# A change to a kernel

A Trainium2 kernel in raw Bass. Each change is traced through the code before it is run; then its result is given, and at the end why.

## The inputs

From the reference program:

~~~python
D_MODEL = 1024
BATCH = 1
SEQ = 256
DEPTH = 2
HEAD_DIM = 64
ATTN_SCALE = HEAD_DIM ** -0.5
ROPE_THETA = 10000.0
Q_BLOCK = 128
NEG_INF = -1e30
NORM_EPS = 1e-6
A_HEADS = D_MODEL // (4 * HEAD_DIM)
A_KV_HEADS = max(1, A_HEADS // 2)
A_WINDOW = 128
B_HEADS = D_MODEL // (4 * HEAD_DIM)
B_KV_HEADS = 1
CMP_STRIDE = 16
CMP_LEN = 2 * CMP_STRIDE
CMP_HIDDEN = 4 * HEAD_DIM
SLC_LEN = 64
SLC_TOPK = 16
NSA_WINDOW = 512
SLC_FORCED_SCORE = 1e9
C_HEAD_DIM = 128
C_HEADS = D_MODEL // (2 * C_HEAD_DIM)
CONV_WIDTH = 4
GDN_CHUNK = 64
D_FF_RAW = -(-8 * D_MODEL // 3)
D_FF = -(-D_FF_RAW // 256) * 256
A_Q = A_HEADS * HEAD_DIM
A_KV = A_KV_HEADS * HEAD_DIM
B_Q = B_HEADS * HEAD_DIM
B_KV = B_KV_HEADS * HEAD_DIM
B_GATES = 3 * B_HEADS
C_QK = C_HEADS * C_HEAD_DIM
MIX_WIDTH = A_Q + B_Q + C_QK
IN_SPLITS = (A_Q, A_KV, A_KV, B_Q, B_KV, B_KV, B_KV, B_KV, B_KV, B_KV, B_GATES, 3 * C_QK, C_QK, C_HEADS, C_HEADS)
IN_WIDTH = sum(IN_SPLITS)
N_HEADS = 16
A_HEADS_2 = 8
def setup_inputs(seed=0):
    out = dict(first_inputs(seed))
    for name, value in second_inputs(seed + 1).items():
        if name != "x":
            out[name + "_2"] = value
    return out
def setup_inputs(seed=0):
    import zlib
    import numpy as np
    out = dict(_drawn_inputs(seed))
    spreads = {}
    factors = {'attn_sinks': 5.828,
     'cmp_pe_k': 8.0,
     'cmp_pe_v': 3.861,
     'idx_k_norm_2': 3.211,
     'ffn_norm_2': 2.752,
     'conv_b_2': 2.769,
     'final_norm_2': 2.835}
    for name, (base, spread) in spreads.items():
        noise = np.random.default_rng([zlib.crc32(name.encode()), seed]).standard_normal(out[name].shape)
        drawn = base * np.exp(spread * noise) if base else spread * noise
        out[name] = jnp.asarray(drawn.astype(out[name].dtype))
    for name, factor in factors.items():
        out[name] = (out[name] * factor).astype(out[name].dtype)
    return out
~~~

## The kernel

This version passes the check below. Parts that the changes do not touch are left out, as marked.

~~~python
import concourse.bass as bass
from concourse import mybir
from contextlib import ExitStack
F32 = mybir.dt.float32
F32R = mybir.dt.float32r
ALU = mybir.AluOpType
ACT = mybir.ActivationFunctionType
AX = mybir.AxisListType
P = 128
S = 256
QT = S // P
D = 1024
KT = D // P
HD = 64
# ... lines 15 to 26 left out
SCALE = HD ** -0.5
# ... lines 28 to 32 left out
NCH = QT * GH
NORM_AHEAD = 3
DEPTH = 3
LEVELS = 7
TAILW = HD + 16
TOKW = 276
GATES, A_COL, B_COL = 256, 268, 272
MOD_COL = 256
BIAS_W = 384
V1 = dict(norm_mix=(0, 8), norm_ffn=(8, 8), ada_b=(16, 48), conv=(64, 48), gnorm=(112, 128), sink=(240, 4),
          a_log=(244, 4), dt=(248, 4), pe_k=(252, 16), pe_v=(268, 16), w2k=(284, 256), w2v=(540, 128))
V1W = 668
# ... lines 45 to 53 stand in the diff
        self.eng, self.sem, self.n = eng, sem, 0
    def mark(self, ins):
        self.n += 1
        ins.then_inc(self.sem, 1)
    def wait(self):
        self.eng.wait_ge(self.sem, self.n)
    def __call__(self, ins):
        self.mark(ins)
        self.wait()
def hybrid_then_mixture(nc, xT, c, vec1, vec2, consts, dist, table, ada, w_mix, w_tok, w_cmp, w_out, w_gu, w_dn,
                        even_in, even_tail, odd_in, w_o2, w_up2, w_dn2, y, bias_dram,
                        bias_wide):
    phases = {}
    halves = []
# ... lines 68 to 70 left out
    KINDS = dict(columns=((2, 4), (1, 2, 3, 4)), tokens=((1, 3), (2, 3)), rows=((1, 3), (2, 3)),
                 down=((1, 2), (2,)), tail=((1,), (1,)), compress=((), ()))
    def phase(name, kinds, size=HALF):
        ph = phases[name] = dict(n0=count["chunk"], e0=count["event"], t0=count["tile"], u0=len(halves), chunks=len(kinds),
                                 at=[], kinds=kinds, tile_event=[])
        for j, kind in enumerate(kinds):
# ... lines 77 to 81 left out
            halves.extend((n, part, size, e + end) for part, end in enumerate(ends))
# ... lines 83 to 92 left out
        for _ in range(n):
# ... lines 94 to 141 left out
    with ctx:
# ... lines 143 to 149 left out
        mix = sb("mix", [P, KT, S])
# ... lines 151 to 184 left out
        mix_lo = split_part("mix_lo", "mix", 0, KT, S)
# ... lines 186 to 193 left out
        def view(at, *shape):
            size = 1
            for n in shape:
                size *= n
            flat = arena[:, at:at + size]
            if len(shape) == 1:
                return flat
            if len(shape) == 2:
                return flat.rearrange("p (a b) -> p a b", a=shape[0])
            return flat.rearrange("p (a b c) -> p a b c", a=shape[0], b=shape[1])
# ... lines 204 to 210 left out
        qd = view(4608, GH, GD)
        kd = view(5120, GH, GD)
        act_T = view(0, FT, S)
        cv = view(FT * S, 2, 2, S)
        kbqT = view(6656, NCH, 2, GD)
# ... lines 216 to 225 stand in the diff
        T1 = view(17408, NCH, HD)
        U = view(3072, NCH, GD)
        wT = view(512, GH, P)
        st = view(12800, GH, GD)
        z = view(19456, QT, GH * GD)
# ... lines 231 to 237 left out
        rot = view(14336, 7, S)
# ... lines 239 to 253 left out
        rel = mix[:, :, :].rearrange("p (a s) n -> p a s n", a=2)
        lg_even = view(19008, DEPTH, NG * S).rearrange("p a (s n) -> p a s n", s=NG)
        score, selm, work = view(22080, QT, S), view(22592, QT, S), sg
        bank = ctx.enter_context(nc.psum_tensor("bank", [P, 8, 512], F32))
        late_squares = mix[:, :, :].rearrange("p (a b) n -> p a (b n)", a=4)
# ... lines 259 to 267 left out
        def const(name):
            at, n = CN[name]
            return cn[:, at:at + n]
        ident = const("ident")
        upper = const("upper")
        def over(ap, n):
            return ap.rearrange("p (a m) -> p a m", a=1).to_broadcast([ap.shape[0], n, ap.shape[1]])
# ... lines 275 to 285 left out
        gemm_ready = sem("gemm_ready")
        gemm_freed = sem("gemm_freed")
# ... lines 288 to 347 left out
        mb_ready = sem("mb_ready")
        t1_ready = sem("t1_ready")
        t1_copied = sem("t1_copied")
        dx_ready = sem("dx_ready")
        x_upd = sem("x_upd")
# ... lines 353 to 359 left out
        z_scaled = sem("z_scaled")
# ... lines 361 to 381 left out
        pool_chain = sem("pool_chain")
        units = []
        stages = {}
        def stage(name, us, logits_at=None):
            stages[name] = (len(units), len(units) + len(us))
            for i, U in enumerate(us):
                U["b"] = (i - len(us)) % DEPTH
                U["lg"] = (lg if logits_at is None else logits_at)[:, U["b"]]
# ... lines 390 to 396 stand in the diff
            us = []
            for qt in range(QT):
                qs, w = slice(qt * P, qt * P + P), P * (qt + 1)
                rows = [(0, LO), (1, LO), (0, HI), (1, HI)]
                us.append(dict(
                    q=[rot[r, t, qs] for t, r in rows], k=[rot[r, 2, 0:w] for _, r in rows], w=w,
                    bias=over(const("causal0") if qt == 0 else const("band1"), NG), sink=vec(l, "sink"),
                    pv=[[(0, 1, LO, 0, lambda kt: tokp[:, kt, 0:HD]), (1, 2, HI, 0, lambda kt: tokp[:, kt, 0:HD])],
                        [(2, 3, LO, 1, lambda kt: tokp[:, kt, HD:2 * HD]), (3, 4, HI, 1, lambda kt: tokp[:, kt, HD:2 * HD])]],
                    start=True, end=True, qs=qs, mix_at=0, gate=None))
            heads = [(0, LO), (1, LO), (0, HI), (1, HI)]
            def both(v):
                return [[(0, 2, LO, 0, v), (2, 4, HI, 0, v)]]
            for qt in range(QT):
                qs, w = slice(qt * P, qt * P + P), P * (qt + 1)
                causal = over(const("causal0") if qt == 0 else const("causal1"), NG)
                cm = const("cmp_mask")[:, qt * N_CMP:(qt + 1) * N_CMP]
                cval = const("cmp_valid")[:, qt * N_CMP:(qt + 1) * N_CMP]
                gates = [small[:, 16 * qt + NG * b:16 * qt + NG * b + NG] for b in range(3)]
                us.append(dict(
                    q=[raw[r, 3 + t, qs] for t, r in heads], k=[kcT[r, :] for _, r in heads], w=N_CMP,
                    bias=over(cm, NG), valid=over(cval, NG), sink=None, gate=gates[0],
                    pv=both(lambda kt: vc[:, :]), start=True, end=False, qs=qs, mix_at=2))
                us.append(dict(
                    q=[rot[r, 3 + t, qs] for t, r in heads],
                    k=[rot[r, 5 if r is LO else 6, 0:w] for _, r in heads], w=w,
                    bias=causal, sink=None, gate=gates[1],
                    pv=both(lambda kt: tokp[:, kt, 2 * HD:3 * HD]), start=False, end=False, qs=qs, mix_at=2))
                us.append(dict(
                    q=[rot[r, 3 + t, qs] for t, r in heads],
                    k=[rot[r, 6 if r is LO else 5, 0:w] for _, r in heads], w=w,
# ... lines 428 to 430 left out
        def biased_units(q0, k0, v0, groups, bset, g0, sel, step=2):
            us = []
            for g in range(groups):
                for qt in range(QT):
                    qs, w = slice(qt * P, qt * P + P), P * (qt + 1)
                    rows = [(0, LO), (1, LO), (0, HI), (1, HI)]
# ... lines 437 to 463 left out
        def _(sp):
            sp.dma_start(c_in[:, :], c).then_inc(c_loaded, 16)
            def load(n, src, size):
                if n >= SLOTS:
                    kind, value = chunk_end[n - SLOTS]
                    sp.wait_ge(gemm_ready if kind == "event" else acc_ready, value)
                sp.dma_start(ring[:, n % SLOTS, 0:size], src).then_inc(slot_in[n % SLOTS], 16)
            def load_phase(name, src, per_chunk, size):
                ph = phases[name]
                n0, e0, chunks = ph["n0"], ph["e0"], ph["chunks"]
# ... lines 474 to 476 left out
                if turns > 1:
                    with sp.Fori(0, turns) as i:
                        for j in range(SLOTS):
                            sp.wait_ge(gemm_ready, i * (SLOTS * per_chunk) + e0 + per_chunk * (j + 1))
# ... lines 481 to 550 left out
        def _(pe):
# ... lines 552 to 561 left out
            def split_half(u, cols):
                n, part, size, _ = halves[u]
# ... lines 564 to 583 left out
            def first_tiles(w, src, ready):
                (wh, wl), (xh, xl) = w, src
                for k in range(KT):
# ... lines 587 to 589 left out
                    for m in range(2):
                        cs = slice(m * P, m * P + P)
                        last = three(bank[:, m, 0:S], (wh[:, k, cs], wl[:, k, cs]), (xh[:, k, :], xl[:, k, :]),
                                     k == 0, k == KT - 1)
                        if k == KT - 1:
                            last.then_inc(gemm_ready, 1)
# ... lines 596 to 602 left out
            def columns_chunk(name, nn, j, src, ready=None, first_bank=0, parts=(0, 1)):
                for part in parts:
# ... lines 605 to 614 left out
                    for m in range(2):
# ... lines 616 to 618 left out
                        if u == 1 and m == 0:
# ... lines 620 to 622 left out
                            channel_tile(out, rest, m * P, src, KT // 2, KT // 2).then_inc(gemm_ready, 1)
                            continue
                        channel_tile(out, w, m * P, src).then_inc(gemm_ready, 1)
            def tokens_chunk(name, nn, j, first_bank=0, parts=(0, 1)):
                for part in parts:
# ... lines 628 to 630 left out
                    for qt in range(QT):
# ... lines 632 to 635 left out
                        if part == 1 or qt == QT - 1:
                            last.then_inc(gemm_ready, 1)
# ... lines 638 to 654 left out
            def ada_dots(m):
                chunk_in(ada_at[m])
                w = ring[:, ada_at[m] % SLOTS, :].rearrange("p (k n) -> p k n", k=KT)
                for k in range(KT):
                    rows = slice(32 * (k % 4), 32 * (k % 4) + 32)
# ... lines 660 to 662 left out
            def half_dots(m, half):
# ... lines 664 to 669 left out
                for k in range(KT):
                    rows = slice(32 * (k % 4), 32 * (k % 4) + 32)
# ... lines 672 to 697 left out
                    last = nc.tensor.matmul(bank[:, U["bank"] + s // 2, (s % 2) * S:(s % 2) * S + U["w"]],
                                            U["q"][s], U["k"][s], start=True, stop=True)
# ... lines 700 to 743 left out
                nc.tensor.matmul(bank[:, 4 + t % 2, 0:S], const("rot"), raw[:, t, :], start=True, stop=True)\
# ... lines 745 to 753 left out
            def input_columns(l, ready):
# ... lines 755 to 764 left out
                for part in range(2):
                    u = phases[f"tok{l}"]["u0"] + part
                    half_in(u)
                    for qt in range(QT):
                        last = token_tile(bank[:, qt, 0:TOKW], split_half(u, TOKW), 0, TOKW, src, qt,
                                          KT // 2 * part, KT // 2)
                        if part == 1 or qt == QT - 1:
                            last.then_inc(gemm_ready, 1)
# ... lines 773 to 787 left out
            def mixing(l):
# ... lines 789 to 791 left out
                for kv in range(2):
# ... lines 793 to 795 left out
                    for k in range(CMP_PAIRS):
                        rows = slice(32 * (k % 4), 32 * (k % 4) + 32)
                        last = nc.tensor.matmul(bank[rows, 6, S * kv:S * kv + S], xpe[:, kv, k, :], w[:, k, :],
                                                start=k < 4, stop=k >= CMP_PAIRS - 4, tile_position=(0, 32 * (k % 4)))
                    last.then_inc(gemm_ready, 1)
# ... lines 801 to 807 left out
                for j, srcs in enumerate(lists):
                    group(l, 6 + j, srcs)
                pe.wait_ge(cmp_rows, l + 1)
                for j in range(4):
                    last = nc.tensor.matmul(bank[:, 7, 16 * j:16 * j + N_CMP], cmp_part[:, j * P:j * P + P],
                                            const("pick")[:, 0:N_CMP], start=True, stop=True)
# ... lines 814 to 823 left out
                w2v = vec(l, "w2v").rearrange("p (a n) -> p a n", a=2)
                for ht in range(2):
                    nc.tensor.matmul(bank[:, 6, 0:N_CMP], w2k[:, ht, :], hid[:, 0, ht, :], start=(ht == 0), stop=(ht == 1))
                for ht in range(2):
                    last = nc.tensor.matmul(bank[0:N_CMP, 6, 64:64 + HD], hid[:, 1, ht, :], w2v[:, ht, :],
# ... lines 829 to 850 stand in the diff
                        half_dots(m + lv, 0)
# ... lines 852 to 873 stand in the diff
                        pe.wait_ge(kc_ready, l + 1)
                    if lv == LEVELS - 1:
                        transposes(u0 + lv)
                        break
                    values(u0 + lv)
# ... lines 879 to 882 left out
                pe.wait_ge(x_upd, (l + 1) * 2 * LEVELS)
                for ch in range(NCH):
                    nc.tensor.matmul(bank[:, ch // 4, (ch % 4) * P:(ch % 4) * P + P], XT[:, ch, :], vb[:, ch, :],
                                     start=True, stop=True)
                for i in range(GH):
                    last = nc.tensor.matmul(bank[:, 2, i * P:i * P + P], kbg[:, i, :], XT[:, GH + i, :],
# ... lines 889 to 921 left out
            def out_half(l, half, k0, k1):
# ... lines 923 to 925 left out
                for m in range(2):
                    cs = slice(m * P, m * P + P)
# ... lines 928 to 932 left out
                    if k1 == KT:
                        last.then_inc(gemm_ready, 1)
            def unsplit_chunk(name, n):
# ... lines 936 to 941 left out
                for k in range(KT):
                    pe.wait_ge(unscaled_ready, done + k + 1)
                    for t in (2, 3, 0, 1):
                        if k == 0 and t == 1:
                            pe.wait_ge(gemm_freed, ph["t0"])
                        cs = slice(t % 2 * P, t % 2 * P + P)
                        last = nc.tensor.matmul(bank[:, WIDE_BANK + t, 0:width], w[:, t // 2, k, cs],
                                                unscaled[:, k, 0:width], start=(k == 0), stop=(k == KT - 1))
                        if k == KT - 1:
                            last.then_inc(gemm_ready, 1)
                    if k == 1:
                        norm_sums(n)
            def up(name, n, m_next=None):
                ph = phases[name]
                u0, t0 = ph["u0"], ph["t0"]
                def one(j, split, free):
                    for part in range(2):
# ... lines 959 to 963 left out
                        for m in range(2):
                            if j > 1 or m == 1:
                                pe.wait_ge(gemm_freed, free + 2 * part + m)
                            channel_tile(bank[:, 2 * part + m, 0:S], w, m * P, (hi_T, h_lo)).then_inc(gemm_ready, 1)
# ... lines 968 to 983 left out
            def down(name, done):
                ph = phases[name]
                def part_sum(j, part):
# ... lines 987 to 998 left out
                    last.then_inc(gemm_ready, 1)
# ... lines 1000 to 1047 left out
            def woven_halves(t0, h0):
                def taken(tiles):
                    pe.wait_ge(gemm_freed, t0 + tiles)
                def columns_half(i, j):
                    half_in(h0 + i)
                    w = split_half(h0 + i, CH // 2)
                    for m in range(2):
                        taken(max(j + m - 2, 0))
                        channel_tile(bank[:, WOVEN[(j + m) % 3], 0:S], w, m * P, (hi_T, h_lo)).then_inc(gemm_ready, 1)
                def tokens_half(i, j, part):
                    half_in(h0 + i)
                    w = split_half(h0 + i, CH // 2)
                    for qt in range(QT):
# ... lines 1061 to 1064 left out
                        if part == 1 or qt == QT - 1:
                            last.then_inc(gemm_ready, 1)
                return taken, columns_half, tokens_half
            def out_part(l, half, k0, k1, tiles=(0, 1)):
# ... lines 1069 to 1071 left out
                for m in tiles:
# ... lines 1073 to 1075 left out
                    cs = slice(m * P, m * P + P)
# ... lines 1077 to 1079 left out
                    if k1 == KT:
                        last.then_inc(gemm_ready, 1)
# ... lines 1082 to 1113 left out
            def even_layer(first):
# ... lines 1115 to 1124 left out
                channel_tile(bank[0:TAILW, WOVEN[4 % 3], 0:S], split_half(h0 + 2, TAILW), 0, (hi_T, h_lo), width=TAILW)\
                    .then_inc(gemm_ready, 1)
# ... lines 1127 to 1129 left out
                nc.tensor.matmul(bank[:, 6, 0:S], const("halves"), tmp[:, 0, :], start=True, stop=True)\
# ... lines 1131 to 1209 left out
                first_tiles(split_half(ph["u0"], CH // 2), (hi_T, h_lo), normalised(first))
# ... lines 1211 to 1280 left out
        def _(act):
            ch = Chain(act, act_chain)
            def norm_squares(n, scale=None, shift=None):
# ... lines 1284 to 1288 left out
                for j in range(4):
# ... lines 1290 to 1303 left out
                    if scale is not None:
                        if j == 0 and shift is not None:
                            nc.scalar.activation(unscaled[:, :, S], shift, ACT.Copy).then_inc(unscaled_ready, 1)
# ... lines 1307 to 1326 left out
            def high(u, turn=None, late_now=False):
                if u >= len(halves) or u in unsplit or (u in late and not late_now):
                    return
                n, part, size, _ = halves[u]
# ... lines 1331 to 1333 left out
                if u >= AHEAD:
                    used = halves[u - AHEAD * (2 if u - AHEAD in unsplit else 1)][3]
                    act.wait_ge(gemm_ready, used if turn is None else turn * (4 * SLOTS) + used)
                nc.scalar.activation(w_hi[:, u % AHEAD, 0:size], ring[:, slot, part * size:(part + 1) * size], ACT.Copy)\
                    .then_inc(w_hi_ready, 3 if u + 1 in unsplit else 1)
            def first_high(u, piece):
# ... lines 1340 to 1342 left out
                else:
                    act.wait_ge(slot_in[slot], 16 * (halves[u][0] // SLOTS + 1))
# ... lines 1345 to 1350 left out
            def ada_rows(m):
# ... lines 1352 to 1354 left out
                nc.scalar.activation(acc[:, m % 2, :], bank[:, ada_bank(m), :], ACT.Copy).then_inc(acc_ready, 1)
# ... lines 1356 to 1361 left out
            def take(name, j, dst, src, func=ACT.Copy):
                act.wait_ge(gemm_ready, phases[name]["tile_event"][j])
# ... lines 1364 to 1380 left out
            def take_conv(l, t):
                act.wait_ge(gemm_ready, phases[f"conv{l}"]["tile_event"][t])
# ... lines 1383 to 1404 left out
            def input_columns(l):
# ... lines 1406 to 1441 left out
                nc.scalar.activation(small[:, 128:144], small[:, 128:144], ACT.Sqrt, bias=const("eps")).then_inc(g_fun, 1)
# ... lines 1443 to 1445 left out
                nc.scalar.activation(Dm, Dm, ACT.Exp)
# ... lines 1447 to 1450 left out
            def mixing(l):
                m = ADA_L * l + ADA_FIRST
                u0 = stages[f"hybrid{l}"][0]
                def group(j, dst):
                    act.wait_ge(gt_ready, 15 * l + j + 1)
                    nc.scalar.activation(dst, four(bank[:, (j - 6) % 4, :]), ACT.Copy).then_inc(gt_copied, 1)
                act.wait_ge(gemm_ready, phases[f"cmp{l}"]["e0"] + 2)
                nc.scalar.activation(cmp_part, bank[:, 6, :], ACT.Copy).then_inc(cmp_rows, 1)
# ... lines 1459 to 1467 left out
                                     bank[:, 7, 0:64].rearrange("p (a n) -> p a n", a=4)[:, :, 0:N_CMP], ACT.Silu)\
                    .then_inc(hid_ready, 1)
                exps(u0)
                act.wait_ge(kc_ps_ready, l + 1)
# ... lines 1472 to 1484 stand in the diff
                        break
                    ada_half(m + lv, 0)
                    copy_pt(u0 + lv)
                    ada_half(m + lv, 1)
                    exps(u0 + lv + 1)
                act.wait_ge(u_ready, l + 1)
                for half in range(2):
                    nc.scalar.activation(U[:, 4 * half:4 * half + 4, :], four(bank[:, half, :]), ACT.Copy)
                nc.scalar.activation(wT, four(bank[:, 2, :]), ACT.Copy).then_inc(u_copied, 1)
                late_high(l, 1, 2)
                act.wait_ge(state_ready, l + 1)
                nc.scalar.activation(st, four(bank[:, 3, :]), ACT.Copy).then_inc(state_copied, 1)
                for cc in range(2):
                    act.wait_ge(o_ready, 2 * l + cc + 1)
                    for i in range(GH):
                        at = GH * cc + i
                        ch.mark(nc.scalar.activation(sq_tok[:, at, :], bank[:, 1 + cc, i * P:i * P + P], ACT.Square,
# ... lines 1502 to 1505 left out
                    at = slice(152 + GH * cc, 156 + GH * cc)
                    nc.scalar.activation(small[:, at], small[:, 144 + GH * cc:148 + GH * cc], ACT.Sqrt,
                                         bias=const("eps"), scale=1.0 / GD).then_inc(o_std, 1)
                    if cc == 0:
                        act.wait_ge(o_evac, evacs_before(stages[f"hybrid{l}"][1]))
                        nc.scalar.activation(hi_T[:, 0:4, :], mix[:, 0:4, :], ACT.Copy).then_inc(mix_hi_ready, 1)
                for cc in range(2):
# ... lines 1513 to 1515 left out
                    nc.scalar.activation(hi_T[:, 4:8, cc * P:cc * P + P], four(bank[:, (3, 1)[cc], :]), ACT.Copy)\
# ... lines 1517 to 1521 left out
            def hidden_high(j):
                at = slice(2 * j, 2 * j + 2) if isinstance(j, int) else bass.ds(j * 2, 2)
                nc.scalar.activation(act_hi[:, at, :], act_T[:, at, :], ACT.Copy).then_inc(act_hi_ready, 1)
# ... lines 1525 to 1528 left out
            for a in range(2):
                nc.scalar.activation(tab_rows[:, a, :], bank[0:16, a, 0:BIAS_W], ACT.Copy).then_inc(tab_copied, 1)
# ... lines 1531 to 1539 left out
            for l in range(L1):
# ... lines 1541 to 1556 left out
                def gate_chunk(j, turn=None):
# ... lines 1558 to 1562 left out
                    for b in range(2):
# ... lines 1564 to 1568 left out
                        act.wait_ge(gemm_ready, step + ph["e0"] + 4 * j + 2 * b + 1)
# ... lines 1570 to 1581 left out
            def squares_and_high(l, n):
                u0 = phases[late_norms[l]]["u0"]
                for k in range(KT):
# ... lines 1585 to 1588 left out
                    nc.scalar.activation(hi_T[:, k, :], h[:, k, :], ACT.Copy).then_inc(h_hi_ready, 1)
# ... lines 1590 to 1605 left out
            def mix_high_woven(tiles, units_done):
                act.wait_ge(o_evac, evacs_before(units_done))
                nc.scalar.activation(mix_hi_woven[:, tiles, :], mix[:, tiles, :], ACT.Copy).then_inc(mix_hi_ready, 1)
# ... lines 1609 to 1612 left out
            def tokens_taken(name, j, at, first, half):
                for qt in range(QT):
                    act.wait_ge(gemm_ready, phases[name]["tile_event"][j + qt])
                    nc.scalar.activation(vv2[:, qt, CH * half:CH * half + CH], bank[:, WOVEN[(first + j + qt) % 3], :],
                                         ACT.Copy, scale=r_column[:, qt:qt + 1]).then_inc(gemm_freed, 1)
# ... lines 1618 to 1627 left out
            def even_layer():
# ... lines 1629 to 1634 left out
                act.wait_ge(gemm_ready, phases["tail"]["tile_event"][0])
                nc.scalar.activation(wi_rows, bank[HD:HD + 16, WOVEN[4 % 3], 0:S], ACT.Copy)
                nc.scalar.activation(qk2[LO, 24, :], bank[LO, WOVEN[4 % 3], 0:S], ACT.Copy)
                nc.scalar.activation(qk2[HI, 24, :], bank[LO, WOVEN[4 % 3], 0:S], ACT.Copy).then_inc(gemm_freed, 1)
# ... lines 1639 to 1726 left out
            for l, woven_layer in enumerate((even_layer, odd_layer)):
# ... lines 1728 to 1734 left out
                def value_chunk(j, turn=None):
# ... lines 1736 to 1745 left out
                    for b in range(2):
                        if turn is None and j == 0:
                            act.wait_ge(tile_scaled, 4 * (L1 + l) + 2 * b + 2)
                        else:
                            act.wait_ge(gemm_ready, step + ph["e0"] + 4 * j + 2 * b + 2)
# ... lines 1751 to 1772 left out
        def _(dve):
# ... lines 1774 to 1785 left out
            def normalise(n, scale, shift=None):
# ... lines 1787 to 1795 left out
                for k in range(KT):
# ... lines 1797 to 1799 left out
                    if shift is None:
                        ins = V.tensor_tensor(h_lo[:, k, :], h[:, k, :], hi_T[:, k, :].bitcast(F32), ALU.subtract)
                    else:
                        ins = V.scalar_tensor_tensor(out=h_lo[:, k, :], in0=h[:, k, :], scalar=shift[:, k:k + 1],
# ... lines 1804 to 1809 left out
            def low(u, turn=None, late_now=False):
                if u >= len(halves) or u in unsplit or (u in late and not late_now):
                    return
                n, part, size, _ = halves[u]
                at = slice(part * size, (part + 1) * size)
                dve.wait_ge(w_hi_ready, u + 1 if turn is None else turn * (2 * SLOTS) + u + 1)
                V.tensor_tensor(w_lo[:, n % SLOTS, at], ring[:, n % SLOTS, at], w_hi[:, u % AHEAD, 0:size].bitcast(F32),
                                ALU.subtract).then_inc(w_lo_ready, 3 if u + 1 in unsplit else 1)
            def scale_tiles(name):
                ph = phases[name]
                dve.wait_ge(gemm_ready, ph["e0"] + 4)
# ... lines 1821 to 1935 left out
            def rope(l, t):
# ... lines 1937 to 1939 left out
                ch(V.tensor_tensor(tmp[:, 1, :], bank[:, 4 + t % 2, 0:S], const("sin"), ALU.mult))
                V.tensor_tensor(rot[:, t, :], tmp[:, 0, :], tmp[:, 1, :], ALU.add).then_inc(rope_done, 1)
# ... lines 1942 to 1953 left out
            def convolution(l, part):
                cw = vec(l, "conv").rearrange("p (j t) -> p j t", j=4)
                dve.wait_ge(gemm_freed, phases[f"conv{l}"]["t0"] + 4 * part + 4)
                for tap in range(3):
                    if tap:
                        ch.wait()
                    for t in range(4 * part, 4 * part + 4):
                        ins = V.scalar_tensor_tensor(out=conv[:, t, :], in0=conv_in[:, t, tap:tap + S],
# ... lines 1962 to 1967 left out
            def input_columns(l):
# ... lines 1969 to 2001 left out
                V.tensor_copy(rot[LO, 6, :], rot[HI, 5, :])
                V.tensor_copy(rot[HI, 6, :], rot[LO, 5, :]).then_inc(rope_done, 1)
                decayed(l)
            def mixing(l):
                u0 = stages[f"hybrid{l}"][0]
                logits(u0)
# ... lines 2008 to 2048 stand in the diff
                    evac(u0 + lv)
                    if lv + 2 < len(range(*stages[f"hybrid{l}"])):
                        logits(u0 + lv + 2)
                low(phases[f"out{l}"]["u0"] + 1, late_now=True)
                dve.wait_ge(u_copied, l + 1)
                dve.wait_ge(ws_ready, l + 1)
                V.tensor_tensor(U[:, GH:NCH], U[:, GH:NCH], bank[:, 0, :].rearrange("p (a n) -> p a n", a=4), ALU.subtract)\
                    .then_inc(vnew_ready, 1)
                dve.wait_ge(z_scaled, l + 1)
                for cc in range(2):
                    dve.wait_ge(o_std, 2 * l + cc + 1)
                    at = slice(152 + GH * cc, 156 + GH * cc)
# ... lines 2061 to 2067 left out
                    if cc == 0:
                        evac(u0 + 7)
                        mix_low(3 * l + 1, slice(0, 4), slice(0, S))
                for cc in range(2):
                    cs = slice(cc * P, cc * P + P)
                    dve.wait_ge(mix_hi_ready, 3 * l + cc + 2)
                    V.tensor_tensor(mix_lo[:, 4:8, cs], bank[:, (3, 1)[cc], :].rearrange("p (a n) -> p a n", a=4),
                                    hi_T[:, 4:8, cs].bitcast(F32), ALU.subtract).then_inc(mix_ready, 1)
# ... lines 2076 to 2078 left out
            def postponed_low(n, k):
                dve.wait_ge(h_hi_ready, KT * split_norms.index(n) + k + 1)
                V.tensor_tensor(h_lo[:, k, :], h[:, k, :], hi_T[:, k, :].bitcast(F32), ALU.subtract).then_inc(h_ready, 1)
# ... lines 2082 to 2088 left out
            def scale_keys(t, name, tiles):
                dve.wait_ge(gemm_freed, phases[name]["t0"] + tiles)
                V.tensor_tensor(qk2[:, t:t + 2, :], qk2[:, t:t + 2, :], over(rstd[:, :], 2), ALU.mult).then_inc(k_scaled, 1)
# ... lines 2092 to 2122 left out
            def residual(name, gate, late=None):
# ... lines 2124 to 2128 left out
                for k in range(KT):
# ... lines 2130 to 2134 left out
                    dve.wait_ge(gemm_ready, ph["tile_event"][k])
                    at = 4 + k % 3 if each == 2 else OUT_BANKS[k] if name in ("o0", "o1") else \
                        MIXED_BANKS[k] if name.startswith("out") else k % 4
                    for part in range(each):
                        ps = bank[:, at, part * S:(part + 1) * S]
                        if gate is None:
                            ins = V.tensor_tensor(x[:, k, :], x[:, k, :], ps, ALU.add)
                        else:
                            ins = V.scalar_tensor_tensor(out=x[:, k, :], in0=ps, scalar=gate[:, k:k + 1], in1=x[:, k, :],
# ... lines 2144 to 2166 left out
            def highest(qt, r0, r1):
                w = P * (qt + 1)
                mask = const("causal0") if qt == 0 else const("causal1")
# ... lines 2170 to 2176 left out
            def modulation(l, m0, m1, read=None):
                at = MOD_COL + 4 * ADA_L * l
                ins = V.tensor_tensor(mod[:, l, 4 * m0:4 * m1], bank[:, 7, at + 4 * m0:at + 4 * m1],
# ... lines 2180 to 2194 left out
            for l in range(L1):
# ... lines 2196 to 2214 left out
                def gate_chunk(j, turn=None):
# ... lines 2216 to 2221 left out
                    for b in range(2):
# ... lines 2223 to 2229 left out
                        dve.wait_ge(gemm_ready, step + ph["e0"] + 4 * j + 2 * b + 2)
# ... lines 2231 to 2253 left out
            def index_sums(i):
                g, qt, w = i // QT, i % QT, P * (i % QT + 1)
                dve.wait_ge(ix_relu, i + 1)
                for s in range(NG):
# ... lines 2258 to 2261 left out
                    else:
                        ins = V.scalar_tensor_tensor(out=score[:, qt, 0:w], in0=src, scalar=col,
# ... lines 2264 to 2443 left out
        def _(pool):
            ch = Chain(pool, pool_chain)
            G = nc.gpsimd
            def probabilities(u):
                U, b, w = units[u], units[u]["b"], units[u]["w"]
                pool.wait_ge(rec_ready, u + 1)
                out = U["lg"][:, :, 0:w]
                ins = G.tensor_tensor(out, out, along(rec[:, b, :], w), ALU.mult)
                if U.get("valid") is not None:
                    ch(ins)
                    ins = G.tensor_tensor(out, out, U["valid"], ALU.mult)
                ins.then_inc(probs_ready, 1)
            def attention(name):
                for u in range(*stages[name]):
                    probabilities(u)
            def load_half(m, half):
                ks = slice(KT // 2 * half, KT // 2 * half + KT // 2)
                pool.dma_start(ada_late[:, ks, :], ada[m].rearrange("p (k n) -> p k n", k=KT)[:, ks, :])\
                    .then_inc(late_in[half], 16)
            def weigh(m, half, m_next):
# ... lines 2464 to 2466 left out
                for k in range(k0, k0 + KT // 2):
                    ch.mark(G.tensor_tensor(ada_late[:, k:k + 1, :], ada_late[:, k:k + 1, :],
                                            along(c_silu[:, k:k + 1], CH), ALU.mult))
                ch.wait()
                if half == 0:
                    pool.wait_ge(mod_ready, m - 1)
                    ch(G.tensor_tensor(out, ada_late[:, 0, :], ada_late[:, 1, :], ALU.add))
                for k in range(max(k0, 2), k0 + KT // 2):
                    last = G.tensor_tensor(out, out, ada_late[:, k, :], ALU.add)
# ... lines 2476 to 2483 left out
            for l in range(L1):
                if l == 0:
                    pool.wait_ge(consts_in, 16 * 2)
                pool.wait_ge(gemm_freed, phases[f"in{l}"]["t0"] + 10)
# ... lines 2488 to 2503 stand in the diff
                    load_half(chunks[0], half)
                for m, m_next in zip(chunks, chunks[1:] + [None]):
                    for half in range(2):
                        weigh(m, half, m_next)
            for name in ("even", "odd"):
                attention(name)
def shape_constants():
# ... lines 2511 to 2513 left out
    parts = {}
    inv = (f(1) / (f(10000.0) ** (np.arange(0, HD, 2, dtype=f) / f(HD)))).astype(f)
    ang = (np.arange(S, dtype=f)[:, None] * inv[None, :]).astype(f)
    parts["cos"] = np.tile(np.cos(ang).T, (4, 1))
    parts["sin"] = np.tile(np.sin(ang).T, (4, 1))
    parts["ident"] = i == j
    parts["rot"] = (j % HD >= HD // 2) * (i == j - HD // 2) * 1.0 - (j % HD < HD // 2) * (i == j + HD // 2) * 1.0
    parts["ones"] = np.ones((P, P))
# ... lines 2522 to 2529 stand in the diff
    parts["causal1"] = np.where(k <= i + P, 0.0, NEG)
    end = np.arange(N_CMP)[None, :] * 16 + 31
    ok = np.concatenate([end <= i + P * qt for qt in range(QT)], axis=1)
    parts["cmp_mask"] = np.where(ok, 0.0, NEG)
    parts["cmp_valid"] = ok
    parts["eps"] = np.full((P, 1), EPS)
# ... lines 2536 to 2541 left out
    seen = d >= 0
# ... lines 2543 to 2547 left out
    return parts, dist
def kernel(**inputs):
# ... lines 2550 to 2558 left out
    def halved(w):
        return np.stack([np.concatenate([pack(w[:, c:c + CH // 2]), pack(w[:, c + CH // 2:c + CH])], axis=1)
# ... lines 2561 to 2565 left out
        return np.stack([lo, hi], axis=2).reshape(w.shape[0], 2 * DFF)
# ... lines 2567 to 2591 left out
    parts, dist = shape_constants()
    knorm = a["idx_k_norm_2"][0]
    parts.update(final1=cols(a["final_norm"]), final2=cols(a["final_norm_2"]),
                 knorm=np.concatenate([knorm, knorm])[:, None])
# ... lines 2596 to 2630 left out
~~~

## The check

Each version is built for the chip and then run in the instruction-level simulator with its race detector on. The run must end, and the outputs must be finite and agree with the reference within bounds. A version can fail by a data race, a semaphore race, a deadlock, NaN or inf, wrong values, a read of memory that it has not written, or a refusal by the build. The simulator fills memory that was never written with NaN and refuses most reads of bytes that still belong to an earlier tile.

## Change 1, to the kernel above

~~~diff
--- before.py
+++ after.py
@@ -45,9 +45,9 @@
 V2 = dict(norm_attn=(0, 8), norm_ffn=(8, 8), conv_w=(16, 132), conv_b=(148, 44))
 V2W = 192
 CN = dict(ones=(0, 128), final1=(128, 8), final2=(136, 8), knorm=(144, 1), eps=(145, 1), pick=(146, 16), cos=(162, 256),
-          sin=(418, 256), ident=(674, 128), rot=(802, 128), halves=(930, 128), upper=(1058, 128), levels=(1186, 896),
-          causal0=(2082, 128), band1=(2210, 256), causal1=(2466, 256), cmp_mask=(2722, 30), cmp_valid=(2752, 30))
-CNW = 2782
+          sin=(418, 256), ident=(674, 128), rot=(802, 128), halves=(930, 128), upper=(1058, 128), levels=(1186, 384),
+          eye=(1570, 64), causal0=(1634, 128), band1=(1762, 256), causal1=(2018, 256), cmp_mask=(2274, 30), cmp_valid=(2304, 30))
+CNW = 2334
 CN_FIRST, V1_FIRST = 162, 112
 class Chain:
     def __init__(self, eng, sem):
@@ -216,10 +216,12 @@
         knT = view(8704, NCH, GD)
         qdT = view(0, GH, GD)
         Dm = view(13312, NCH, P)
-        MT = view(5632, NCH, P)
+        M_cross = view(5632, NCH, HD)
+        MT = view(6144, NCH, HD)
         QKT = view(1024, NCH, P)
-        MbT = h[:, :, :].rearrange("p (a c) n -> p a (c n)", a=2).rearrange("p a (c n) -> p a c n", c=NCH)
-        X = mix[:, 4:8, :].rearrange("p c (a n) -> p (c a) n", a=2)
+        MbT = h[:, :, :].rearrange("p (a c) n -> p a (c n)", a=4).rearrange("p a (c n) -> p a c n", c=NCH)
+        X = mix[:, 4:6, :].rearrange("p c (a n) -> p (c a) n", a=4)
+        XTd = mix[:, 6:8, :].rearrange("p c (a n) -> p (c a) n", a=4)
         cmp_part = view(5632, CH)
         tok = pT[:, :, :, :].rearrange("p a t n -> p a (t n)").rearrange("p a (c n) -> p a c n", c=NCH)
         XT = view(16384, NCH, P)
@@ -390,7 +392,6 @@
                 U["bank"] = 4 if logits_at is None else 2
             units.extend(us)
         LO, HI = slice(0, HD), slice(HD, P)
-        BLOCKS = ((LO, LO), (HI, HI))
         def of_chunks(ap):
             return ap.rearrange("p (c n) -> p c n", c=NCH)
         def hybrid_units(l):
@@ -829,22 +830,20 @@
                                             start=(ht == 0), stop=(ht == 1))
                 last.then_inc(kc_ps_ready, 1)
                 for lv in range(LEVELS):
-                    here, there = (0, 2) if lv % 2 == 0 else (2, 0)
-                    pe.wait_ge(mb_ready, l * LEVELS + lv + 1)
+                    if lv < LEVELS - 1:
+                        pe.wait_ge(mb_ready, l * (LEVELS - 1) + lv + 1)
                     if lv:
                         pe.wait_ge(x_upd, l * 2 * LEVELS + 2 * (lv - 1) + 1)
                     if lv < LEVELS - 1:
                         for ch in range(NCH):
-                            for d, (rows, cs) in enumerate(BLOCKS):
-                                ins = nc.tensor.matmul(bank[rows, here + d, HD * ch:HD * ch + HD], MbT[rows, lv % 2, ch, cs],
-                                                       X[rows, ch, cs] if lv else ident[rows, cs], start=True, stop=True)
-                                if ch == NCH - 1:
-                                    ins.then_inc(t1_ready, 1)
+                            for rows in (LO, HI):
+                                ins = nc.tensor.matmul(bank[rows, 0, HD * ch:HD * ch + HD], MbT[rows, lv % 4, ch, :],
+                                                       X[rows, ch, :] if lv else const("eye")[rows, :], start=True, stop=True)
                     else:
                         for ch in range(NCH):
-                            ins = nc.tensor.matmul(bank[HI, here, HD * ch:HD * ch + HD], MbT[LO, lv % 2, ch, HD:P],
-                                                   X[LO, ch, 0:HD], start=True, stop=True)
-                        ins.then_inc(t1_ready, 2)
+                            ins = nc.tensor.matmul(bank[HI, 0, HD * ch:HD * ch + HD], M_cross[LO, ch, :],
+                                                   X[LO, ch, :], start=True, stop=True)
+                    ins.then_inc(t1_ready, 1)
                     if lv:
                         modulations(m + lv - 1, m + lv)
                     if lv < 6:
@@ -852,22 +851,22 @@
                     if lv < LEVELS - 1:
                         transposes(u0 + lv)
                     if lv:
-                        pe.wait_ge(t1_copied, l * 2 * (LEVELS - 1) + 2 * lv)
+                        pe.wait_ge(t1_copied, l * (LEVELS - 1) + lv)
                         pe.wait_ge(x_upd, l * 2 * LEVELS + 2 * lv)
                     if 0 < lv < LEVELS - 1:
                         for ch in range(NCH):
-                            for d, (rows, cs) in enumerate(BLOCKS):
-                                ins = nc.tensor.matmul(bank[rows, there + d, HD * ch:HD * ch + HD], XT[rows, ch, cs],
+                            for rows in (LO, HI):
+                                ins = nc.tensor.matmul(bank[rows, 1, HD * ch:HD * ch + HD], XTd[rows, ch, :],
                                                        T1[rows, ch, :], start=True, stop=True)
                         ins.then_inc(dx_ready, 1)
                         for ch in range(NCH):
-                            for d, (rows, cs) in enumerate(BLOCKS):
-                                ins = nc.tensor.matmul(bank[rows, here + d, HD * ch:HD * ch + HD], T1[rows, ch, :],
-                                                       XT[rows, ch, cs], start=True, stop=True)
+                            for rows in (LO, HI):
+                                ins = nc.tensor.matmul(bank[rows, 2, HD * ch:HD * ch + HD], T1[rows, ch, :],
+                                                       XTd[rows, ch, :], start=True, stop=True)
                         ins.then_inc(dx_ready, 1)
                     elif lv:
                         for ch in range(NCH):
-                            ins = nc.tensor.matmul(bank[LO, there, HD * ch:HD * ch + HD], T1[HI, ch, :],
+                            ins = nc.tensor.matmul(bank[LO, 2, HD * ch:HD * ch + HD], T1[HI, ch, :],
                                                    XT[HI, ch, HD:P], start=True, stop=True)
                         ins.then_inc(dx_ready, 2)
                     if lv == 0:
@@ -1472,13 +1471,11 @@
                 nc.scalar.activation(kcT[:, :], bank[:, 6, 0:N_CMP], ACT.Copy)
                 nc.scalar.activation(vc[:, :], bank[0:N_CMP, 6, 64:64 + HD], ACT.Copy).then_inc(kc_ready, 1)
                 for lv in range(LEVELS):
-                    for d, (rows, _) in enumerate(BLOCKS if 0 < lv < LEVELS - 1 else ()):
-                        act.wait_ge(t1_ready, l * 2 * LEVELS + 2 * lv + d + 1)
-                        nc.scalar.activation(T1[rows], of_chunks(bank[rows, (2 if lv % 2 else 0) + d, :]), ACT.Copy)\
-                            .then_inc(t1_copied, 1)
+                    if lv:
+                        rows = slice(0, P) if lv < LEVELS - 1 else HI
+                        act.wait_ge(t1_ready, l * LEVELS + lv + 1)
+                        nc.scalar.activation(T1[rows], of_chunks(bank[rows, 0, :]), ACT.Copy).then_inc(t1_copied, 1)
                     if lv == LEVELS - 1:
-                        act.wait_ge(t1_ready, (l + 1) * 2 * LEVELS)
-                        nc.scalar.activation(T1[HI], of_chunks(bank[HI, 0, :]), ACT.Copy).then_inc(t1_copied, 2)
                         late_high(l, 0, 1)
                         exps(u0 + lv + 1)
                         copy_pt(u0 + lv)
@@ -2008,41 +2005,35 @@
                 for b in range(4):
                     dve.wait_ge(kq_ready, 4 * l + b + 1)
                     ps = bank[:, b, :].rearrange("p (i a n) -> p i a n", i=2, a=2)
-                    ch.mark(V.tensor_tensor(MT[:, 2 * b:2 * b + 2], ps[:, :, 0, :], Dm[:, 2 * b:2 * b + 2], ALU.mult))
+                    for out, rows, cs in ((MT, LO, LO), (MT, HI, HI), (M_cross, LO, HI)):
+                        ch.mark(V.tensor_tensor(out[rows, 2 * b:2 * b + 2], ps[rows, :, 0, cs], Dm[rows, 2 * b:2 * b + 2, cs], ALU.mult))
                     ch.mark(V.tensor_tensor(QKT[:, 2 * b:2 * b + 2], ps[:, :, 1, :], Dm[:, 2 * b:2 * b + 2], ALU.mult))
                 ch.wait()
                 if l:
-                    dve.wait_ge(mb_ready, l * LEVELS)
-                V.tensor_tensor(MbT[:, 0], MT, over(const("levels")[:, 0:P], NCH), ALU.mult).then_inc(mb_ready, 1)
+                    dve.wait_ge(mb_ready, l * (LEVELS - 1))
+                V.tensor_tensor(MbT[:, 0], MT, over(const("levels")[:, 0:HD], NCH), ALU.mult).then_inc(mb_ready, 1)
                 recip(u0)
                 logits(u0 + 1)
                 for lv in range(LEVELS):
-                    here, there = (0, 2) if lv % 2 == 0 else (2, 0)
                     done = l * 2 * (LEVELS - 1) + 2 * (lv - 1)
                     if lv == 0:
-                        dve.wait_ge(mb_ready, l * LEVELS + 1)
-                        for d, (rows, cs) in enumerate(BLOCKS):
-                            dve.wait_ge(t1_ready, l * 2 * LEVELS + d + 1)
-                            ins = V.tensor_tensor(X[rows, :, cs], over(ident[rows, cs], NCH), of_chunks(bank[rows, here + d, :]),
-                                                  ALU.subtract)
-                        ins.then_inc(x_upd, 1)
-                        for half in range(2):
-                            hs = slice(4 * half, 4 * half + 4)
-                            ins = V.tensor_tensor(XT[:, hs], over(ident, 4), MbT[:, 0, hs], ALU.subtract)
-                        ins.then_inc(x_upd, 1)
+                        dve.wait_ge(mb_ready, l * (LEVELS - 1) + 1)
+                        dve.wait_ge(t1_ready, l * LEVELS + 1)
+                        V.tensor_tensor(X, over(const("eye"), NCH), of_chunks(bank[:, 0, :]), ALU.subtract).then_inc(x_upd, 1)
+                        V.tensor_tensor(XTd, over(const("eye"), NCH), MbT[:, 0], ALU.subtract).then_inc(x_upd, 1)
                     elif lv < LEVELS - 1:
                         dve.wait_ge(dx_ready, done + 1)
-                        for d, (rows, cs) in enumerate(BLOCKS):
-                            ins = V.tensor_tensor(X[rows, :, cs], X[rows, :, cs], of_chunks(bank[rows, there + d, :]), ALU.subtract)
-                        ins.then_inc(x_upd, 1)
+                        V.tensor_tensor(X, X, of_chunks(bank[:, 1, :]), ALU.subtract).then_inc(x_upd, 1)
                         dve.wait_ge(dx_ready, done + 2)
-                        for d, (rows, cs) in enumerate(BLOCKS):
-                            ins = V.tensor_tensor(XT[rows, :, cs], XT[rows, :, cs], of_chunks(bank[rows, here + d, :]), ALU.subtract)
+                        if lv < LEVELS - 2:
+                            ins = V.tensor_tensor(XTd, XTd, of_chunks(bank[:, 2, :]), ALU.subtract)
+                        else:
+                            for rows in (LO, HI):
+                                ins = V.tensor_tensor(XT[rows, :, rows], XTd[rows], of_chunks(bank[rows, 2, :]), ALU.subtract)
                         ins.then_inc(x_upd, 1)
                     else:
                         dve.wait_ge(dx_ready, done + 2)
-                        V.tensor_tensor(XT[LO, :, HD:P], XT[LO, :, HD:P], of_chunks(bank[LO, there, :]), ALU.subtract)\
-                            .then_inc(x_upd, 2)
+                        V.tensor_scalar(XT[LO, :, HD:P], of_chunks(bank[LO, 2, :]), -1.0, None, ALU.mult).then_inc(x_upd, 2)
                     recip(u0 + lv + 1)
                     if lv == LEVELS - 1:
                         low(phases[f"out{l}"]["u0"], late_now=True)
@@ -2488,16 +2479,28 @@
                 z4 = z.rearrange("p c (h n) -> p (c h) n", h=GH)
                 G.tensor_tensor(z4, z4, over(vec(l, "gnorm"), NCH), ALU.mult).then_inc(z_scaled, 1)
                 u0 = stages[f"hybrid{l}"][0]
-                for lv in range(LEVELS):
-                    probabilities(u0 + lv)
-                    if lv + 1 < LEVELS:
-                        if lv == 0:
-                            pool.wait_ge(mb_ready, l * LEVELS + 1)
-                        else:
-                            pool.wait_ge(t1_ready, l * 2 * LEVELS + 2 * lv)
-                        lm = const("levels")[:, (lv + 1) * P:(lv + 2) * P]
-                        G.tensor_tensor(MbT[:, (lv + 1) % 2], MT, over(lm, NCH), ALU.mult).then_inc(mb_ready, 1)
-                probabilities(u0 + 7)
+                pool.wait_ge(z_scaled, l + 1)
+                pool.wait_ge(gemm_ready, phases[f"cmp{l}"]["e0"] + 2)
+                ch(G.memset(XT[HI, :, 0:HD], 0.0))
+                def mask(lv):
+                    if lv == 1:
+                        pool.wait_ge(mb_ready, l * (LEVELS - 1) + 1)
+                    if lv == 4:
+                        pool.wait_ge(x_upd, l * 2 * LEVELS + 2)
+                    if lv == 5:
+                        pool.wait_ge(t1_ready, l * LEVELS + 2)
+                    lm = const("levels")[:, lv * HD:(lv + 1) * HD]
+                    G.tensor_tensor(MbT[:, lv % 4], MT, over(lm, NCH), ALU.mult).then_inc(mb_ready, 1)
+                mask(1)
+                probabilities(u0)
+                mask(2)
+                probabilities(u0 + 1)
+                mask(3)
+                mask(4)
+                probabilities(u0 + 2)
+                mask(5)
+                for u in range(u0 + 3, u0 + 8):
+                    probabilities(u)
                 pool.wait_ge(h_ready, norm_end[2 * l + 1])
                 chunks = ada_alone[(2 + ADA_FIRST) * l:(2 + ADA_FIRST) * (l + 1)]
                 for half in range(2):
@@ -2522,8 +2525,10 @@
     parts["halves"] = i // HD == j // HD
     parts["pick"] = i % 32 == np.arange(16)[None, :]
     parts["upper"] = i <= j
-    parts["levels"] = np.concatenate([(i // (2 * b) == j // (2 * b)) & (i // b % 2 == 0) & (j // b % 2 == 1)
-                                      for b in (1 << n for n in range(LEVELS))], axis=1)
+    r, c = i % HD, j[:, 0:HD]
+    parts["levels"] = np.concatenate([(r // (2 * b) == c // (2 * b)) & (r // b % 2 == 0) & (c // b % 2 == 1)
+                                      for b in (1 << n for n in range(LEVELS - 1))], axis=1)
+    parts["eye"] = r == c
     k = np.arange(S)[None, :]
     parts["causal0"] = np.where(j <= i, 0.0, NEG)
     parts["band1"] = np.where((k <= i + P) & (k > i), 0.0, NEG)
~~~

### Trace

1. The diff, in order.
- `CN`: `levels` shrinks 896 to 384, `eye` is added with 64, and `CNW` becomes 2334.
- Views: `M_cross` at 5632, `MT` at 6144 (8x64 each), `MbT` as four slots in `h`, `X` in `mix[4:6]`, `XTd` in `mix[6:8]`. `BLOCKS` goes.
- PE: T1 goes to bank 0, dX to bank 1, dXT to bank 2. `mb_ready` counts 6 per layer, `t1_ready` 7, `t1_copied` 6.
- ACT: one T1 copy per level. DVE: split M products, whole-partition updates, `XT` written only at levels 5 and 6.
- Pool: memset of `XT[HI, :, 0:HD]`, and masks 1 to 5 issued earlier.
- Constants: 64-wide masks and `eye`.

2. Constants. 1186+384=1570, +64=1634, +128=1762, +256=2018, +256=2274, +30=2304, +30=2334, so the table closes. `k <= i + P`, with `k` of shape (1,256), forces `i` to be (128,1), and `i == j` then makes `j` (1,128). So `r` is (128,1), `c` is (1,64), each mask is (128,64), and six of them give 384. `eye` is (128,64).

3. Shapes. `mix[:, 4:6, :]` holds 512 elements per partition and a=4 gives n=64, so `X` is [P,8,64]. `XTd` is the same. `h` has 2048 elements; four slots of 512 give [P,4,8,64]. `M_cross` ends at 6144, `MT` at 6656, and `kbqT` starts at 6656. No overlap.

4. `M_cross` and `cmp_part` share 5632 to 6144. Could DVE overwrite `cmp_part` too early? The old `MT` covered those bytes with its b=0 and b=1 writes. The new code writes 5632..5760 at b=0 and the rest at b=1..3, so no byte there is written earlier. Of the upper half, 6144..6272 is now written after the first `kq_ready` instead of the third. PE issues the `pick` matmuls after the printed `group` calls; other owners of 6144..6656 are in left-out lines and cannot be judged.

5. Algebra of M. `MT[LO]` takes columns LO, `MT[HI]` takes columns HI, and `M_cross[LO]` takes columns HI. The old level 6 mask selected exactly rows below 64 and columns from 64, all ones, so the unmasked `M_cross` equals the old operand. `M_cross[HI]` is never written; PE reads only `M_cross[LO, ch, :]`. In each product, `ps[rows]`, `Dm[rows]` and `out[rows]` start on one partition, with one PSUM input.

6. `mb_ready`, layer 0. DVE gives 1, mask(1) waits for 1 and gives 2, and masks 2 to 5 give 3 to 6. PE at level lv waits for lv+1: 1 at level 0, 4 at level 3, 6 at level 5, none at level 6. In layer 1 DVE waits for 6 before giving 7, and mask(1) waits for 7. The two incrementing engines are ordered.

7. Slots. Level 4 reuses slot 0, read by PE at level 0 and by DVE in `XTd = eye - MbT[:, 0]`. Mask(4) waits `x_upd` l*14+2; that increment follows the DVE read, and DVE had waited `t1_ready` l*7+1. Mask(5) reuses slot 1 after `t1_ready` l*7+2, the end of level 1's matmuls. Slots 2 and 3 are written once per layer.

8. T1. PE increments `t1_ready` once per level. ACT waits 2 at level 1, 4 at level 3 and 7 at level 6. `t1_copied` reaches 6, and PE waits `l * 6 + lv`. Is T1 still read when ACT rewrites it? At level 2 the signal comes from a matmul issued after level 1's dX matmuls; the Trainium skill's tensor-engine page says matmuls complete in program order, so those reads are done.

9. Bank 0 reuse: PE at level 1 waits `x_upd` 1, after DVE's read. At level 2 PE had already waited `t1_copied` 1 before level 1's dX. Banks 1 and 2: the dX of level 2 waits `x_upd` 4, after both DVE reads of level 1. Level 0 overwrites a kq bank only after `mb_ready` 1, which follows all four kq reads and `ch.wait()`. Bank 0 for the later U product is written after `x_upd` 14 and `t1_copied` 6.

10. `x_upd` and `dx_ready`. Two per level give 14 and 12. DVE changes `X` after `dx_ready` done+1, when PE's T1 matmuls reading X have completed. `XTd` changes only after done+2. At level 6 PE waits 11 for X and 12 for XT.

11. Does every part of `XT` get written? The `XT[rows, :, rows]` writes at level 5 fill both diagonal blocks from `XTd`, `XT[LO, :, HD:P]` becomes minus bank 2 at level 6, and `XT[HI, :, 0:HD]` is the memset's zero. The old cross block was 0 minus the same product. PE reads `XT[HI, ch, HD:P]` at level 6 after `x_upd` 12, so the diagonal is there.

12. Memset ordering. Pool waits its completion through `ch`, then mask(1) increments `mb_ready`, which PE waits on before any later read of `XT`. The risk is an earlier reader of 16384..17408. The wait on `gemm_ready` at `cmp` e0+2 covers PE's compression matmuls with `xpe`; which buffers lie at that offset is left out. GpSimd cannot access PSUM, and the operand is in SBUF.

13. Deadlock? Pool now waits `mb_ready` before `probabilities(u0)`. DVE gives it before `recip(u0)` and needs only `kq_ready` there. Mask(4) needs DVE level 0, which needs PE's first T1. Mask(5) needs PE level 1's T1, behind `transposes(u0)`, and `probabilities(u0)` is already issued. `probabilities(u0 + 2)` needs DVE level 1, behind `transposes(u0 + 1)`, served by `probabilities(u0 + 1)`. Masks 4 and 5 both precede `probabilities(u0 + 3)`. No cycle.

14. PE bank sharing. The old code sent LO and HI row tiles to banks `here + d`; the new one sends both to `bank[rows, 0, ...]`. Do they collide? The LO tile writes partitions 0..63, the HI tile 64..127, so quadrants 0-1 against 2-3. The Trainium skill's PSUM page quotes a vendor guide forbidding different row tiles in one bank at once, yet its measured collision is for one bank and one quadrant, and its rule is to guard by bank and quadrant. No quadrant is shared here. The `start=True` clears are also per bank and quadrant, and no group accumulates. By the measured rule this closes; by the quoted wording it remains a doubt.

15. Forecast. Counts, slots, shapes and algebra all close. The riskiest new access is the pair of row tiles in one bank, closed by the disjoint `rows` in `bank[rows, 0, HD * ch:HD * ch + HD]`; next comes the early memset of `XT`, guarded by `pool.wait_ge(gemm_ready, phases[f"cmp{l}"]["e0"] + 2)`. A pass is expected; a race or bank conflict at one of those two is the alternative.

Verdict before the run: it passes the check (chance of passing: 72 in 100).

### Result

The version passed the check. It also gave the right result on a Trainium2 chip.

## Why change 1 passed

A near version failed with a data race:

~~~text
RaceCondition: Serialization hazard (Pool instruction with Q7 core 4 writing SBUF partitions 64-79 then Pool instruction with Q7 core 0 writing SBUF partitions 64-79): the earlier instruction is Pool instruction #6 and engine Pool is only synchronized with Pool instructions through #4 when the current instruction issues; two Q7 cores both reading, or both writing, the same 16 SBUF partitions at the same time can corrupt data and hang the Pool engine (seen on trn2 hardware). Make the Pool engine wait for the earlier instruction's completion before it issues the current one.
Earlier instruction:
[cut]
~~~

From that version to this one:

~~~diff
--- before.py
+++ after.py
@@ -2480,4 +2480,5 @@
                 G.tensor_tensor(z4, z4, over(vec(l, "gnorm"), NCH), ALU.mult).then_inc(z_scaled, 1)
                 u0 = stages[f"hybrid{l}"][0]
+                pool.wait_ge(z_scaled, l + 1)
                 pool.wait_ge(gemm_ready, phases[f"cmp{l}"]["e0"] + 2)
                 ch(G.memset(XT[HI, :, 0:HD], 0.0))
~~~

The change adds `ch(G.memset(XT[HI, :, 0:HD], 0.0))`, a Pool instruction whose operand starts at partition 64. Its Q7 cores count from that start, so core 0 writes partitions 64-79. The Pool instruction printed before it, `G.tensor_tensor(z4, z4, over(vec(l, "gnorm"), NCH), ALU.mult)`, spans the partitions from 0, so its core 4 writes 64-79.

The two tiles need not overlap in bytes. The rule, stated by the message, is that two cores both reading or both writing the same 16 partitions at once can corrupt data and hang the engine. The Trainium skill's GPSIMD page adds that consecutive Pool instructions are no barrier between the cores.

The near version lacks only `pool.wait_ge(z_scaled, l + 1)`. Its message shows core 4 and then core 0 writing 64-79, with Pool synchronized only through #4 while the earlier instruction is #6. The one added line waits for the semaphore that the `z4` multiply raises, and it stands right before the memset, the only printed Pool instruction there that starts at partition 64; with it the version passes, so the pair is the `z4` multiply and the memset. The existing `gemm_ready` wait concerns PE's progress and did not close it.

In this version the multiply's `.then_inc(z_scaled, 1)` gives one increment per layer, and Pool waits for l + 1 before the memset. After it, `ch` waits for the memset's completion before `mask(1)` returns to operands starting at partition 0. Both switches of start partition are therefore closed.

The trace in hindsight. The forecast was right, but its reasons missed the real risk. Step 12 chose the memset and correctly used `ch` for what follows.

Step 12 is false in "The risk is an earlier reader of 16384..17408": an earlier Pool write to partitions 64-79, at whatever offset, was also a risk, and `pool.wait_ge(z_scaled, l + 1)` closes it. Step 15's guard, the `gemm_ready` wait, stands in the failing version too.

Step 13 says DVE "needs only `kq_ready` there"; DVE also waits on its chain and, in layer 1, on `mb_ready` 6, which layer 0 supplies, so no cycle follows.

Steps 4 and 12 leave other owners of reused bytes to left-out lines. The pass and chip result settle step 14's doubt for these row tiles in separate quadrants.

To carry over. When a change adds a Pool instruction whose operand starts at another partition than its Pool neighbours, recount the Q7 cores from each start. Then look for a completion wait on Pool both before and after it, even if the tiles share no bytes.
